# A change to a kernel

A Trainium2 kernel in Tile. Each change is traced through the code before it is run; then its result is given, and at the end why.

## The inputs

From the reference program:

~~~python
D_MODEL = 1024
BATCH = 1
SEQ = 1024
DEPTH = 2
N_MIXERS = 2
N_ATTN_LAYERS = (DEPTH + N_MIXERS - 1) // N_MIXERS
N_GMLP_LAYERS = DEPTH // N_MIXERS
HEAD_DIM = 64
N_HEADS = D_MODEL // HEAD_DIM
N_KV_HEADS = N_HEADS // 4
KV_GROUP = N_HEADS // N_KV_HEADS
Q_WIDTH = N_HEADS * HEAD_DIM
KV_WIDTH = N_KV_HEADS * HEAD_DIM
QKV_WIDTH = Q_WIDTH + 2 * KV_WIDTH
Q_BLOCK = 128
ROPE_THETA = 10000.0
ROPE_PAIRS_AXIS = HEAD_DIM // 4
GRID_W = 64
GMLP_FFN = 6 * D_MODEL
GMLP_HALF = GMLP_FFN // 2
GMLP_CHUNK = 128
GMLP_GROUPS = 16
GMLP_GROUP_WIDTH = GMLP_HALF // GMLP_GROUPS
MLP_HIDDEN = 4 * D_MODEL
N_MOD = 6
EPS = 1e-6
kernel_name = "hybrid_gqa_gmlp_adaln_encoder"
_drawn_inputs = setup_inputs
def setup_inputs(seed: int = 0) -> dict:
    key = jax.random.key(seed)
    ks = jax.random.split(key, 20)
    def nrm(k, shape, scale):
        return jax.random.normal(k, shape, jnp.float32) * scale
    return {
        "x": nrm(ks[0], (BATCH, SEQ, D_MODEL), 1.0),
        "c": nrm(ks[1], (BATCH, D_MODEL), 1.0),
        "ada_w": nrm(ks[2], (DEPTH, D_MODEL, N_MOD * D_MODEL), 0.5 * D_MODEL ** -0.5),
        "ada_b": nrm(ks[3], (DEPTH, N_MOD * D_MODEL), 0.01),
        "norm1_g": 1.0 + nrm(ks[4], (DEPTH, D_MODEL), 0.05),
        "norm2_g": 1.0 + nrm(ks[5], (DEPTH, D_MODEL), 0.05),
        "attn_w_qkv": nrm(ks[6], (N_ATTN_LAYERS, D_MODEL, QKV_WIDTH), D_MODEL ** -0.5),
        "attn_q_norm_g": 1.0 + nrm(ks[7], (N_ATTN_LAYERS, HEAD_DIM), 0.05),
        "attn_k_norm_g": 1.0 + nrm(ks[8], (N_ATTN_LAYERS, HEAD_DIM), 0.05),
        "attn_w_o": nrm(ks[9], (N_ATTN_LAYERS, Q_WIDTH, D_MODEL), Q_WIDTH ** -0.5),
        "gmlp_w_in": nrm(ks[10], (N_GMLP_LAYERS, D_MODEL, GMLP_FFN), D_MODEL ** -0.5),
        "gmlp_b_in": nrm(ks[11], (N_GMLP_LAYERS, GMLP_FFN), 0.01),
        "gmlp_ln_g": 1.0 + nrm(ks[12], (N_GMLP_LAYERS, GMLP_HALF), 0.05),
        "gmlp_ln_b": nrm(ks[13], (N_GMLP_LAYERS, GMLP_HALF), 0.01),
        "gmlp_w_s": nrm(ks[14], (N_GMLP_LAYERS, GMLP_GROUPS, GMLP_CHUNK, GMLP_CHUNK), GMLP_CHUNK ** -0.5),
        "gmlp_b_s": 1.0 + nrm(ks[15], (N_GMLP_LAYERS, GMLP_GROUPS, GMLP_CHUNK), 0.05),
        "gmlp_w_out": nrm(ks[16], (N_GMLP_LAYERS, GMLP_HALF, D_MODEL), GMLP_HALF ** -0.5),
        "mlp_w_in": nrm(ks[17], (DEPTH, D_MODEL, MLP_HIDDEN), D_MODEL ** -0.5),
        "mlp_w_out": nrm(ks[18], (DEPTH, MLP_HIDDEN, D_MODEL), MLP_HIDDEN ** -0.5),
    }
def setup_inputs(seed=0):
    import zlib
    import numpy as np
    out = dict(_drawn_inputs(seed))
    spreads = {}
    factors = {'norm1_g': 3.169,
     'attn_q_norm_g': 8.0,
     'attn_k_norm_g': 8.0,
     'gmlp_b_in': 8.0,
     'gmlp_ln_g': 5.684,
     'gmlp_ln_b': 48.039,
     'gmlp_b_s': 5.513}
    for name, (base, spread) in spreads.items():
        noise = np.random.default_rng([zlib.crc32(name.encode()), seed]).standard_normal(out[name].shape)
        drawn = base * np.exp(spread * noise) if base else spread * noise
        out[name] = __import__('jax').numpy.asarray(drawn.astype(out[name].dtype))
    for name, factor in factors.items():
        out[name] = (out[name] * factor).astype(out[name].dtype)
    return out
~~~

## The kernel

This version passes the check below. Parts that the changes do not touch are left out, as marked.

~~~python
import math
from contextlib import ExitStack
import numpy as np
import concourse.bass as bass
import concourse.tile as tile
from concourse import mybir
from concourse._compat import with_exitstack
from concourse.masks import make_identity
F32 = mybir.dt.float32
F32R = mybir.dt.float32r
AF = mybir.ActivationFunctionType
ALU = mybir.AluOpType
AX = mybir.AxisListType
PSUM = bass.MemoryType.PSUM
P = 128
D = 1024
KT = 8
SEQ = 1024
HALF = 512
NH = 16
NKV = 4
HD = 64
EPS = 1e-6
CB = 512
INS = (
    "xT", "cond", "condc", "ada", "adan", "ada_b", "ng", "wqkv", "qkg", "wo", "wu", "wv", "bu", "bv",
    "lng", "lnb", "ws", "bs", "wgo", "wi", "wm", "rope", "sel",
)
@with_exitstack
def encoder_kernel(ctx: ExitStack, tc: tile.TileContext, t: dict, out: bass.AP):
    nc = tc.nc
    V, S, G, T = nc.vector, nc.scalar, nc.gpsimd, nc.tensor
    const = ctx.enter_context(tc.tile_pool(name="const", bufs=1))
    small = ctx.enter_context(tc.tile_pool(name="small", bufs=3))
    mem = ctx.enter_context(tc.tile_pool(name="mem", bufs=1))
    uid = [0]
    def nm(s):
        uid[0] += 1
        return f"{s}_{uid[0]}"
    def pin(ins):
        tc.keep_in_program_order(ins)
    def slot(dt=F32, shape=(P, 512)):
        return mem.tile(list(shape), dt, tag="t", name=nm("t"), bufs=SLOTS["t"])
    def xslot(dt=F32):
        return mem.tile([P, 512], dt, tag="x", name=nm("x"), bufs=SLOTS["x"])
    part = {}
    def cut(n):
        if part:
            part["es"].close()
        es = ExitStack()
        part.update(es=es, n=n, pool=es.enter_context(tc.tile_pool(name=nm("part"), bufs=1)))
    def cwide(dt=F32, shape=(1024,)):
        return part["pool"].tile([P] + list(shape), dt, tag="c", name=nm("c"), bufs=4)
    def cslot(dt=F32):
        return part["pool"].tile([P, 512], dt, tag="c", name=nm("c"), bufs=8)
    def wide(tag, dt=F32, shape=(1024,)):
        if tag == "c":
            return cwide(dt, shape)
        return mem.tile([P] + list(shape), dt, tag=tag, name=nm(tag), bufs=SLOTS[tag])
    def f32(ap):
        return ap.bitcast(F32)
    ident = const.tile([P, P], F32, name="ident")
    make_identity(nc, ident)
    identr = const.tile([P, P], F32R, name="identr")
    V.tensor_copy(identr, ident)
    ones = const.tile([P, P], F32, name="ones")
    V.memset(ones, 1.0)
    epst = const.tile([P, 1], F32, name="epst")
    V.memset(epst, EPS)
    kw = (KT, P)
    plan = [(("wo", m), kw) for m in (*range(KT), *range(WA))]
    issued = []
    def issue_w():
        key, shape = plan[len(issued)]
        raw = wide("w", F32, shape)
        src = t[key[0]]
        for i in key[1:]:
            src = src[i]
        nc.sync.dma_start(raw, src)
        hi = wide("s", F32R, shape)
        lo = wide("s", F32R, shape)
        S.copy(hi, raw)
        G.tensor_tensor(lo, raw, f32(hi), ALU.subtract)
        issued.append((key, hi, lo))
    used = [0]
    def load_w(*key):
        i = used[0]
        used[0] += 1
        while len(issued) < min(i + 1 + AHEAD, len(plan)):
            issue_w()
        k, hi, lo = issued[i]
        issued[i] = None
        assert k == key, (k, key)
        return hi, lo
    mod = const.tile([P, 2, 6, KT], F32, name="mod")
    adab = const.tile([P, 2, 6, KT], F32, name="adab")
    condc = const.tile([P, KT], F32, name="condc")
    ng = const.tile([P, 2, 2, KT], F32, name="ng")
    amod = const.tile([P, 2, 2, KT], F32, name="amod")
    cond = []
    def mod_load(layer, j, k, tag="w", late=True):
        raw = wide(tag)
        ld = nc.sync.dma_start(raw, t["ada"][layer, j * KT + k])
        if tag == "w" and late:
            pin(ld)
        acc = mod[:, layer, j, k : k + 1]
        ins = V.scalar_tensor_tensor(raw, raw, 1.0, cond[0], ALU.mult, ALU.mult, accum_out=acc)
        if late:
            pin(ins)
        V.tensor_tensor(acc, acc, adab[:, layer, j, k : k + 1], ALU.add)
    def mod_scale(layer, which, k):
        V.scalar_tensor_tensor(amod[:, layer, which, k : k + 1], mod[:, layer, 3 * which + 1, k : k + 1],
                               1.0, ng[:, layer, which, k : k + 1], ALU.add, ALU.mult)
    pending = [(0, j, k) for j in (2, 4, 3, 5) for k in range(KT)]
    pending += [(1, j, k) for j in (3, 5) for k in range(KT)]
    class Slabs:
        def __init__(self, groups):
            self.load = [(g, dt) for g in groups for dt in range(KT)]
            self.work = list(self.load)
            self.raw, self.acc, self.ends, self.n = {}, {}, [], 0
        def ahead(self, n):
            while self.load and len(self.raw) < n:
                g, dt = self.load.pop(0)
                self.raw[(g, dt)] = wide("w")
                nc.sync.dma_start(self.raw[(g, dt)], t["adan"][g[0], g[1], dt])
        def step(self, bank, go):
            self.n += 1
            if self.ends and self.n >= self.ends[0][0]:
                self.end(self.ends.pop(0)[1], bank)
            if not go or not self.work:
                return
            self.ahead(3)
            g, dt = self.work.pop(0)
            raw = self.raw.pop((g, dt))
            if dt == 0:
                self.acc[g] = wide("s")
                pin(G.tensor_scalar(self.acc[g], raw, condc[:, 0:1], None, ALU.mult))
            else:
                pin(G.tensor_scalar(raw, raw, condc[:, dt : dt + 1], None, ALU.mult))
                pin(G.tensor_tensor(self.acc[g], self.acc[g], raw, ALU.add))
            if dt == KT - 1:
                self.ends.append((self.n + 3, g))
        def end(self, g, bank):
            layer, j = g
            acc = self.acc.pop(g)
            ps = bank("am")[:, :KT]
            for k in range(KT):
                pin(T.matmul(ps[:, k : k + 1], acc[:, k * P : (k + 1) * P], ones[:, 0:1], start=True, stop=True))
            V.tensor_tensor(mod[:, layer, j], ps, adab[:, layer, j], ALU.add)
            if j in (1, 4):
                which = j // 3
                V.scalar_tensor_tensor(amod[:, layer, which], mod[:, layer, j], 1.0, ng[:, layer, which],
                                       ALU.add, ALU.mult)
    slabs = Slabs([(1, 1), (1, 0), (1, 2), (1, 4)])
    def mods(n, tag="w"):
        for _ in range(min(n, len(pending))):
            layer, j, k = pending.pop(0)
            mod_load(layer, j, k, tag)
            if j in (1, 4):
                mod_scale(layer, j // 3, k)
    def rsqrt_small(ms, n):
        sd = small.tile([P, n], F32, tag="sd", name=nm("sd"))
        S.activation(sd, ms, AF.Sqrt)
        y = small.tile([P, n], F32, tag="y", name=nm("y"))
        V.reciprocal(y, sd)
        e = small.tile([P, n], F32, tag="e", name=nm("e"))
        V.tensor_tensor(e, y, y, ALU.mult)
        V.tensor_tensor(e, e, ms, ALU.mult)
        V.tensor_scalar(e, e, -0.5, 1.5, ALU.mult, ALU.add)
        r = small.tile([P, n], F32, tag="r", name=nm("r"))
        V.tensor_tensor(r, y, e, ALU.mult)
        return r
    class SquareSum:
        def __init__(self):
            self.acc = None
        def add(self, xk, eng=V):
            sq = slot()
            S.activation(sq, xk, AF.Square)
            if self.acc is None:
                self.acc = sq
            else:
                eng.tensor_tensor(self.acc, self.acc, sq, ALU.add)
    def norm_rstd(sqs, bank):
        return norm_rb(norm_ss(sqs, bank), bank)
    def norm_ss(sqs, bank):
        acc = sqs.acc
        ps = bank("ss")[:, :4]
        for j in range(4):
            T.matmul(ps[:, j : j + 1], acc[:, j * P : (j + 1) * P], ones[:, 0:1], start=True, stop=True)
        ms = small.tile([P, 4], F32, tag="ms", name=nm("ms"))
        V.tensor_scalar(ms, ps, 1.0 / D, EPS, ALU.mult, ALU.add)
        r = rsqrt_small(ms, 4)
        dg = slot()
        for j in range(4):
            V.tensor_scalar_mul(dg[:, j * P : (j + 1) * P], ident, r[:, j : j + 1])
        return dg
    def norm_rb(dg, bank):
        ps = bank("rb")
        T.matmul(ps, ones, dg, start=True, stop=True)
        rb = slot()
        S.copy(rb, ps)
        return rb
    def norm_u(xk, layer, which, k, rb):
        u = slot()
        V.scalar_tensor_tensor(u, xk, amod[:, layer, which, k : k + 1], rb, ALU.mult, ALU.mult)
        return u
    def norm_hl(u, layer, which, k):
        sh = mod[:, layer, 3 * which, k : k + 1]
        hi = slot(F32R)
        S.activation(hi, u, AF.Identity, bias=sh)
        lo = slot(F32R)
        V.scalar_tensor_tensor(lo, u, sh, f32(hi), ALU.add, ALU.subtract)
        return hi, lo
    def norm_apply(xt, layer, which, rb):
        us, hs = [], []
        for k in range(KT + 1):
            if k < KT:
                us.append(norm_u(xt[k], layer, which, k, rb))
            if k:
                hs.append(norm_hl(us[k - 1], layer, which, k - 1))
        return hs
    def split(src, eng=None):
        hi, lo = slot(F32R), slot(F32R)
        S.copy(hi, src)
        (eng or V).tensor_tensor(lo, src, f32(hi), ALU.subtract)
        return hi, lo
    def norm_h(xk, layer, which, k, rb, eng):
        u = slot()
        eng.tensor_tensor(u, xk, rb, ALU.mult)
        S.activation(u, u, AF.Identity, scale=amod[:, layer, which, k : k + 1],
                     bias=mod[:, layer, 3 * which, k : k + 1])
        return u
    def forms_a(xt, layer, which, rb):
        f = {"raw": {}}
        def step(k):
            if k < KT:
                f["raw"][k] = norm_h(xt[k], layer, which, k, rb, G if k in NA else V)
            if k:
                f[("1" if k < 5 else "2", (k - 1) % 4)] = split(f["raw"][k - 1])
        f["todo"] = [lambda k=k: step(k) for k in range(KT + 1)]
        return f
    def more(f, n=1, left=0):
        while f["todo"] and (n > 0 or (left is not None and len(f["todo"]) > left)):
            f["todo"].pop(0)()
            n -= 1
    def forms_b(f, xt, layer, which, rb, order):
        raw = f.pop("raw")
        src = {q: [None] * 4 for q in "345678"}
        src["4"] = [raw[kt + 4] for kt in range(4)]
        b12, b22, t3 = src["5"], src["3"], src["7"]
        def h(kt):
            b12[kt] = norm_h(xt[kt], layer, which, kt, rb, G if kt in NB[which] else V)
            b22[kt] = norm_h(xt[kt + 4], layer, which, kt + 4, rb, G if kt + 4 in NB[which] else V)
        def forms(kt):
            if kt == 0:
                h(0)
            if kt < 3:
                h(kt + 1)
            b11, b21 = raw.pop(kt), raw.pop(kt + 4)
            t3[kt], t2 = slot(), slot()
            V.tensor_tensor(t3[kt], b22[kt], b12[kt], ALU.subtract)
            V.tensor_tensor(t2, b11, t3[kt], ALU.add)
            f[("6", kt)] = split(t2)
            G.tensor_tensor(b12[kt], b12[kt], b11, ALU.subtract)
            G.tensor_tensor(b21, b21, t2, ALU.subtract)
        def later(q):
            for kt in range(4):
                f[(q, kt)] = split(src[q][kt])
                src[q][kt] = None
        return [lambda kt=kt: forms(kt) for kt in range(4)] + [lambda q=q: later(q) for q in order]
    def winograd(wsrc, npair, f, sink, first=0, hook=None):
        kept = min(first, 2)
        loads = [2 * p for p in range(kept)] + [2 * p + 1 for p in range(kept)]
        loads += list(range(2 * kept, 2 * npair))
        raws = {}
        passing = {}
        def load():
            if loads:
                m = loads.pop(0)
                raws[m] = wide("w")
                nc.sync.dma_start(raws[m], wsrc(m))
        def load_passing(q, p):
            if kept <= p < first and q in "12":
                passing[(q, p)] = slot()
                i = 4 * int(q) - 4
                nc.sync.dma_start(passing[(q, p)], wsrc(2 * p)[:, i : i + 4])
        units = [(q, p) for q in "12" for p in range(first)]
        early = len(units)
        for p in range(npair):
            units += [(q, p) for q in ("65473" if p < first else "1265473")]
        sf = {}
        def half(p, q):
            i = int(q[1]) - 1
            return raws[2 * p + int(q[0]) - 1][:, i * 512 : (i + 1) * 512]
        def prep(i):
            q, p = units[i]
            if i + TA < early:
                load_passing(*units[i + TA])
            if (q, p) in passing:
                sf[(q, p)] = split(passing.pop((q, p)))
                return
            w_ = wide("s", F32R)
            hi, lo = w_[:, :512], w_[:, 512:]
            sf[(q, p)] = hi, lo
            src = half(p, {"1": "11", "2": "12", "6": "11", "5": "21", "4": "22", "7": "22", "3": "12"}[q])
            e = G if i < IG else V
            if q == "6":
                a11, a21, a22 = (half(p, c) for c in ("11", "21", "22"))
                e.tensor_tensor(a21, a21, a22, ALU.add)
                e.tensor_tensor(a11, a21, a11, ALU.subtract)
            elif q == "4":
                a12 = half(p, "12")
                e.tensor_tensor(a12, a12, half(p, "11"), ALU.subtract)
            elif q == "7":
                e.tensor_tensor(src, src, half(p, "11"), ALU.subtract)
            S.copy(hi, src)
            V.tensor_tensor(lo, src, f32(hi), ALU.subtract)
            if q == "3":
                for m in (2 * p, 2 * p + 1):
                    del raws[m]
                    load()
        c1, c3 = {}, {}
        def run(q, p):
            hi, lo = sf.pop((q, p))
            ps = (bank_y if q in "257" else bank_x)("w" + q)
            for kt in range(4):
                th, tl = f[(q, kt)]
                a = slice(kt * P, (kt + 1) * P)
                T.matmul(ps, hi[:, a], th, start=kt == 0, stop=False)
                T.matmul(ps, hi[:, a], tl, start=False, stop=False)
                T.matmul(ps, lo[:, a], th, start=False, stop=kt == 3)
            if q == "1":
                c1[p] = cslot()
                S.copy(c1[p], ps)
            elif q == "2":
                c = cslot()
                V.tensor_tensor(c, ps, c1[p], ALU.add)
                sink(c, 2 * p, 0)
            elif q == "6":
                V.tensor_tensor(c1[p], ps, c1[p], ALU.add)
            elif q == "5":
                c3[p] = cslot()
                V.tensor_tensor(c3[p], ps, c1[p], ALU.add)
            elif q == "4":
                V.tensor_tensor(c1[p], ps, c1[p], ALU.add)
            elif q == "7":
                c = c1.pop(p)
                V.tensor_tensor(c, ps, c, ALU.add)
                sink(c, 2 * p + 1, 0)
                c = cslot()
                V.tensor_tensor(c, ps, c3[p], ALU.add)
                sink(c, 2 * p + 1, 1)
            elif q == "3":
                c = c3.pop(p)
                V.tensor_tensor(c, ps, c, ALU.add)
                sink(c, 2 * p, 1)
        for _ in range(4):
            load()
        for u in units[:TA]:
            load_passing(*u)
        for i in range(LA):
            prep(i)
        for i in range(len(units)):
            if i + LA < len(units):
                prep(i + LA)
            if early and i in (0, early // 2):
                more(f, 0, 4 if i == 0 else 0)
            run(*units[i])
            if hook:
                hook(i)
    cut(4)
    def load_x(hf, k):
        x_ = xslot()
        nc.sync.dma_start(x_, t["xT"][k * P : (k + 1) * P, hf * HALF : (hf + 1) * HALF])
        return x_
    p_x = ctx.enter_context(tc.tile_pool(name="p_x", bufs=4, space=PSUM))
    def bank_x(s, shape=(P, 512), dt=F32):
        return p_x.tile(list(shape), dt, tag="mm", name=nm(s))
    def bank_y(s, shape=(P, 512), dt=F32):
        return p_y.tile(list(shape), dt, tag="mm", name=nm(s))
    rowsum = const.tile([P, 8, NH], F32, name="rowsum")
    es_a = ctx.enter_context(ExitStack())
    ps_s = es_a.enter_context(tc.tile_pool(name="ps_s", bufs=2, space=PSUM))
    def bank_s(s, shape=(P, 512), dt=F32):
        return ps_s.tile([P, SEQ], dt, tag="s", name=nm(s))[: shape[0], : shape[1]]
# ... lines 386 to 389 left out
    if True:
        wq = {}
        def qkv_w(cb, kp, eng, keep=False):
            raw = wide("c", F32, (2, CB))
            nc.sync.dma_start(raw, t["wqkv"][cb, kp])
            for i in range(2):
                if not keep:
                    hi, lo = slot(F32R), slot(F32R)
                else:
                    hl = wide("s" if kp < 2 else "w", F32R)
                    hi, lo = hl[:, :CB], hl[:, CB:]
                S.copy(hi, raw[:, i])
                eng.tensor_tensor(lo, raw[:, i], f32(hi), ALU.subtract)
                wq[(cb, 2 * kp + i)] = (hi, lo)
        def qkv_mm(cb, kp, ps, hp):
            for i in range(2):
                k = 2 * kp + i
                wh, wl = wq[(cb, k)]
                for j in range(4):
                    hh = hp[k][0][:, j * P : (j + 1) * P]
                    hl = hp[k][1][:, j * P : (j + 1) * P]
                    T.matmul(ps[j], hh, wh, start=k == 0, stop=False)
                    T.matmul(ps[j], hh, wl, start=False, stop=False)
                    T.matmul(ps[j], hl, wh, start=False, stop=k == KT - 1)
        def banks(y):
            if not y:
                return [bank_x("qkv") for _ in range(4)]
            r = []
            for _ in range(2):
                b = ps_s.tile([P, SEQ], F32, tag="s", name=nm("qkv"))
                r += [b[:, :512], b[:, 512:]]
            return r
        def k_copies(ps):
            raws = []
            for jj in range(2):
                raw = slot()
                for i in range(2):
                    S.copy(raw[:, i * 256 : (i + 1) * 256], ps[2 * jj + i][:, :256])
                raws.append(raw)
            return raws
        def q_copies(ps):
            raws = []
            for j in range(4):
                raw = slot()
                S.copy(raw, ps[j])
                raws.append(raw)
            return raws
        def values(hf, ps):
            for j in range(4):
                v_ = slot(F32R)
                vv = v_.rearrange("p (g s d) -> p g s d", g=NKV, s=2)
                pv = ps[j][:, 256:].rearrange("p (g d) -> p g d", g=NKV)
                S.copy(vv[:, :, 0], pv)
                pin(V.tensor_tensor(vv[:, :, 1], pv, f32(vv[:, :, 0]), ALU.subtract))
                vt[hf * 4 + j] = v_
        def heads(ap, nt=1):
            return ap.rearrange("p (t h d) -> p t h d", t=nt, d=HD)
        def qk_sums(src):
            ss = small.tile([P, len(src), 8], F32, tag="qss", name=nm("qss"))
            for j in range(len(src)):
                sq = slot()
                S.activation(sq, src[j], AF.Square)
                V.tensor_reduce(ss[:, j], sq.rearrange("p (h d) -> p h d", d=HD), AX.X, ALU.add)
            return ss
        def qk_rope(src, i, tt, nt=1):
            def tab(s, a, n):
                c = rt[i][s][:, tt * HD : (tt + nt) * HD].rearrange("p (t d) -> p t d", t=nt)[:, :, a : a + n]
                return c.unsqueeze(2).broadcast_to([P, nt, 8 // nt, n])
            dst, t2 = slot(), slot()
            xv, tv = heads(src, nt), heads(t2, nt)
            V.tensor_tensor(heads(dst, nt), xv, tab(0, 0, HD), ALU.mult)
            for a, b in ((0, 32), (32, 0)):
                V.tensor_tensor(tv[:, :, :, a : a + 32], xv[:, :, :, b : b + 32], tab(1, a, 32), ALU.mult)
            G.tensor_tensor(dst, dst, t2, ALU.add)
            return dst
        def qk_rstd(ss):
            ms = ss.rearrange("p a b -> p (a b)")
            V.tensor_scalar(ms, ms, 1.0 / HD, EPS, ALU.mult, ALU.add)
            return rsqrt_small(ms, ms.shape[1])
        def q_sums(src):
            return qk_rstd(qk_sums(src))
        def qk_scale(dst, r, j):
            h8 = dst.rearrange("p (h d) -> p h d", d=HD)
            G.tensor_tensor(h8, h8, r[:, j * 8 : (j + 1) * 8].unsqueeze(2).broadcast_to([P, 8, HD]), ALU.mult)
        def q_rope(hf, cb, src, r, js):
            for j in js:
                d = qk_rope(src[j], 0, hf * 4 + j)
                qk_scale(d, r, j)
                qn[(hf * 4 + j, cb - 1)] = d
        def k_rows(hf, src):
            kd = [qk_rope(src[j], 1, hf * 4 + 2 * j, 2) for j in range(2)]
            r = qk_rstd(qk_sums(src))
            for j in range(2):
                qk_scale(kd[j], r, j)
            return kd
        def k_split(kd):
            kk = []
            for j in range(4):
                kh, kl = slot(F32R), slot(F32R)
                src = heads(kd[j // 2], 2)[:, j % 2].unsqueeze(2).broadcast_to([P, NKV, 2, HD])
                hv = kh.rearrange("p (g s d) -> p g s d", g=NKV, s=2)
                S.copy(hv, src)
                V.tensor_tensor(kl.rearrange("p (g s d) -> p g s d", g=NKV, s=2), src, f32(hv), ALU.subtract)
                kk.append((kh, kl))
            return kk
        def kstacks(hf, kk, bank):
            for g in range(NKV):
                for s in range(2):
                    pt = bank("kt", dt=F32R)
                    for j in range(4):
                        T.transpose(pt[:, j * P : (j + 1) * P], kk[j][s][:, g * P : (g + 1) * P], identr)
                    d_ = xslot(F32R)
                    S.copy(d_, f32(pt))
                    kst[(g, hf, s)] = d_
# ... lines 504 to 522 left out
        def first_h(kp):
            us = []
            for k in (2 * kp, 2 * kp + 1):
                tag = "w" if kp < SW else "c"
                mod_load(0, 1, k, tag, False)
                mod_scale(0, 0, k)
                mod_load(0, 0, k, tag, False)
            for k in (2 * kp, 2 * kp + 1):
                us.append(norm_u(xs[k], 0, 0, k, rb))
            for i in range(2):
                hs.append(norm_hl(us[i], 0, 0, 2 * kp + i))
        rt = []
        def tables():
# ... lines 536 to 539 left out
            for i in range(2):
                for s in range(2):
                    nc.sync.dma_start(gb[:, (2 * i + s) * HD : (2 * i + s + 1) * HD],
                                      t["qkg"][i, s : s + 1].broadcast_to([P, HD]))
            for i in range(2):
                row = []
                for s in range(2):
                    r_ = slot()
                    g_ = gb[:, (2 * i + s) * HD : (2 * i + s + 1) * HD]
                    V.scalar_tensor_tensor(
                        r_.rearrange("p (a d) -> p a d", d=HD),
                        cs[s].rearrange("p (a d) -> p a d", d=HD),
                        0.125 if i == 0 else 1.0,
                        g_.unsqueeze(1).broadcast_to([P, 8, HD]), ALU.mult, ALU.mult)
                    row.append(r_)
                rt.append(row)
# ... lines 556 to 627 left out
        q_rope(1, 1, r1, rr, (0, 1))
    x = [[None] * KT, [None] * KT]
    on = {}
    sel = []
    ot = {}
    rT = {}
    def load_sel():
        for i in range(2):
            raw, s_ = slot(F32, (32, 512)), slot(F32R, (32, 512))
            nc.sync.dma_start(raw, t["sel"][:, i * 512 : (i + 1) * 512])
            V.tensor_copy(s_, raw)
            sel.append(s_)
    def wo_sums(hf):
        ri = small.tile([P, 4, NH], F32, tag="ri", name=nm("ri"), bufs=1)
        V.reciprocal(ri, rowsum[:, 4 * hf : 4 * hf + 4])
        rs = small.tile([P, 4, 2, NH], F32R, tag="rs", name=nm("rs"), bufs=1)
        V.tensor_copy(rs[:, :, 0], ri)
        V.tensor_tensor(rs[:, :, 1], ri, f32(rs[:, :, 0]), ALU.subtract)
        pt = bank_x("rt", (32, 512), F32R)
        for j in range(4):
            T.transpose(pt[:, j * P : (j + 1) * P], rs[:, j].rearrange("p s h -> p (s h)"), identr)
        rT[hf] = slot(F32R, (32, 512))
        S.copy(rT[hf], f32(pt))
    def wo_prep(hf, dt):
        pb = bank_x("bc")
        T.matmul(pb, sel[dt // 4][:, (dt % 4) * P : (dt % 4 + 1) * P], rT[hf], start=True, stop=True)
        o_ = ot.pop((dt, hf))
        V.tensor_tensor(o_, o_, pb, ALU.mult)
        hi, lo = slot(F32R), slot(F32R)
        S.copy(hi, o_)
        (G, V)[hf].tensor_tensor(lo, o_, f32(hi), ALU.subtract)
        on[(dt, hf)] = (hi, lo)
    def wo_mm(m, halves, bank):
        wh, wl = load_w("wo", m)
        ps = {hf: bank("wo") for hf in halves}
        for hf in halves:
            for k in range(KT):
                hi, lo = on[(k, hf)]
                T.matmul(ps[hf], wh[:, k], hi, start=k == 0, stop=False)
                T.matmul(ps[hf], wh[:, k], lo, start=False, stop=False)
                T.matmul(ps[hf], wl[:, k], hi, start=False, stop=k == KT - 1)
        for hf in halves:
            V.scalar_tensor_tensor(x[hf][m], ps[hf], mod[:, 0, 2, m : m + 1], x[hf][m], ALU.mult, ALU.add)
            (sqA, sqB)[hf].add(x[hf][m])
    sqA, sqB = SquareSum(), SquareSum()
    with ExitStack() as es:
        def q_stage(qq, g):
            qh = []
            for j in range(2):
                q_ = qn[(2 * qq + j, g // 2)]
                src = q_[:, (g % 2) * 256 : (g % 2) * 256 + 256].rearrange("p (h d) -> p h d", h=4)
                d_ = slot(F32R)
                dv = d_.rearrange("p (h s d) -> p h s d", h=4, s=2)
                G.tensor_copy(dv[:, :, 0], src)
                G.tensor_tensor(dv[:, :, 1], src, f32(dv[:, :, 0]), ALU.subtract)
                qh.append(d_)
            return qh
        def q_trans(qh, hp, qst, bank=bank_x):
            pt = bank("qt", dt=F32R)
            for h in range(2):
                for j in range(2):
                    pin(T.transpose(pt[:, (2 * h + j) * P : (2 * h + j + 1) * P],
                                    qh[j][:, (2 * hp + h) * P : (2 * hp + h + 1) * P], identr))
            d_ = slot(F32R)
            pin(S.copy(d_, f32(pt)))
            qst.append(d_)
        class Unit:
            pass
        def s_stage(u, j):
            ps = ps_s.tile([P, SEQ], F32, tag="s", name=nm("s"))
            lhs = u.qst[u.h4 // 2][:, ((u.h4 % 2) * 2 + j) * P : ((u.h4 % 2) * 2 + j + 1) * P]
            for sh in range(2):
                for s in range(2):
                    pin(T.matmul(ps[:, sh * 512 : (sh + 1) * 512], lhs, kst[(u.g, sh, s)],
                                 start=s == 0, stop=s == 1))
            mx = small.tile([P, 1], F32, tag="mx", name=nm("mx"))
            pin(V.tensor_reduce(mx, ps, AX.X, ALU.max, negate=True))
            u.s.append((ps, mx))
        def e_stage(u, j):
            ps, mx = u.s[j]
            p_ = wide("c")
            pin(S.activation(p_, ps, AF.Exp, bias=mx,
                             accum_out=rowsum[:, 2 * u.qq + j, u.head : u.head + 1]))
            u.p.append(p_)
        def t_stage(u, sp):
            pt = bank_x("t")
            for s in range(2):
                for j in range(2):
                    pin(T.transpose(pt[:, (2 * s + j) * P : (2 * s + j + 1) * P],
                                    u.p[j][:, (2 * sp + s) * P : (2 * sp + s + 1) * P], ident))
            hi = slot(F32R)
            pin(S.copy(hi, pt))
            u.t.append((pt, hi))
        def h_stage(u, sp):
            pt, hi = u.t[sp]
            lo = slot(F32R)
            pin(V.tensor_tensor(lo, pt, f32(hi), ALU.subtract))
            u.pt.append((hi, lo))
# ... lines 726 to 746 left out
        def f_stage(u, _):
            dst, src = u.fin
            pin(G.tensor_tensor(dst, src, dst, ALU.add))
# ... lines 750 to 779 left out
        for i in range(nu + 2):
            u0 = units[i] if i < nu else None
            u1 = units[i - 1] if 0 < i <= nu else None
            u2 = units[i - 2] if i > 1 else None
            if u0:
                if i % 4 == 0:
# ... lines 786 to 817 left out
    p_y = ctx.enter_context(tc.tile_pool(name="p_y", bufs=4, space=PSUM))
    dram = ctx.enter_context(tc.tile_pool(name="dram", bufs=1, space=bass.MemoryType.DRAM))
    class Out:
        def __init__(self, wsrc, forms, nblk, gate):
            self.wsrc, self.forms, self.nblk, self.gate = wsrc, forms, nblk, gate
            self.n = 28 * nblk
            self.tail = 8 * nblk
            self.w, self.raw, self.f, self.sf, self.acc, self.ps = {}, {}, {}, {}, {}, {}
            last = nblk - 1
            self.units = [(b, q, p) for b in range(nblk) for q in "12647" for p in range(4)]
            self.units += [(b, q, p) for q in "53" for b in (last, *range(last)) for p in range(4)]
            self.kept = {(b, q, p): dram.tile([P, 512], F32, name=nm("wf"))
                         for b in range(last) for q in "53" for p in range(4)}
            todo = []
            def at(i, fn, *args):
                todo.append((max(i, -OUT_PRE), len(todo), fn, args))
            for i, (b, q, p) in enumerate(self.units):
                if q == "1":
                    at(i - LO - LW, self.load_w, b, "11", p)
                elif q == "2":
                    at(i - LO - (LW if b else LW2), self.load_w, b, "22", p)
                    if p % 2 == 0:
                        at(i - LO - LW, self.load_w2, b, "12", p // 2)
                        at(i - LO - (LW if b else LW2), self.load_w2, b, "21", p // 2)
                elif q in "53" and b < last:
                    at(i - LO - LK, self.load_kept, b, q, p)
            for i in range(0, self.n, 4):
                for kt in range(4):
                    at(i + kt - FS - FA, self.load_f, self.units[i][:2] + (kt,))
            for i in range(0, self.n, 4):
                for kt in range(4):
                    at(i + kt - FS, self.split_f, self.units[i][:2] + (kt,))
            for i in range(self.n):
                at(i - LO, self.prep, i)
            self.todo = sorted(todo, key=lambda e: e[:2])
        def ahead(self, i):
            while self.todo and self.todo[0][0] <= i:
                _, _, fn, args = self.todo.pop(0)
                fn(*args)
        def load_w(self, b, c, p):
            a = slot()
            nc.sync.dma_start(a, self.wsrc[b, int(c[0]) - 1, int(c[1]) - 1, p // 2][:, p % 2])
            self.w[(b, c, p)] = a
        def load_w2(self, b, c, s):
            a = wide("wc"[b == self.nblk - 1], F32, (2, 512))
            nc.sync.dma_start(a, self.wsrc[b, int(c[0]) - 1, int(c[1]) - 1, s])
            for i in range(2):
                self.w[(b, c, 2 * s + i)] = a[:, i]
        def load_kept(self, *k):
            self.w[k] = slot()
            nc.sync.dma_start(self.w[k], self.kept[k])
        def keep(self, b, q, p, a):
            if b < self.nblk - 1:
                nc.sync.dma_start(self.kept[(b, q, p)], a)
            else:
                self.w[(b, q, p)] = a
        def load_f(self, k):
            b, q, kt = k
            self.raw[k] = slot()
            nc.sync.dma_start(self.raw[k], self.forms[4 * b + kt][q])
        def split_f(self, k):
            self.f[k] = split(self.raw.pop(k))
        def prep(self, i):
# ... lines 881 to 897 left out
            V.tensor_tensor(lo, src, f32(hi), ALU.subtract)
        def run(self, hook=None, done=None):
            for i in range(self.n):
                self.ahead(i)
# ... lines 902 to 924 left out
        def add(self, hf, j, p, v):
            m = 2 * p + j
            V.scalar_tensor_tensor(x[hf][m], v, self.gate[:, m : m + 1], x[hf][m], ALU.mult, ALU.add)
        def take(self, i, b, q, p, ps, done):
            acc = self.acc
            def add(hf, j, v):
                self.add(hf, j, p, v)
# ... lines 932 to 966 left out
    OUT_FORMS = "1234567"
    def spread(tiles, dst, spare, eng):
        b11, b12, b21, b22 = (tiles[a] for a in ((0, 0), (0, 1), (1, 0), (1, 1)))
        t3 = spare()
        eng.tensor_tensor(t3, b22, b12, ALU.subtract)
        eng.tensor_tensor(b12, b12, b11, ALU.subtract)
        eng.tensor_tensor(b11, b22, b12, ALU.subtract)
        eng.tensor_tensor(b21, b21, b11, ALU.subtract)
        return [lambda: nc.sync.dma_start(dst["7"], t3), lambda: nc.sync.dma_start(dst["5"], b12),
                lambda: nc.sync.dma_start(dst["6"], b11), lambda: nc.sync.dma_start(dst["4"], b21)]
    def early(q):
        return {(0, 0): "1", (1, 0): "2", (1, 1): "3"}.get(q)
    def forms_dram(n):
        return [{q: dram.tile([P, 512], F32, name=nm("hf")) for q in OUT_FORMS} for _ in range(n)]
    xd = [[dram.tile([P, 512], F32, name=nm("xd")) for _ in range(KT)] for _ in range(2)]
    def spill(hf, ks=range(KT)):
        for k in ks:
            pin(nc.sync.dma_start(xd[hf][k], x[hf][k]))
    def load_xs(hf, odd):
        for k in range(odd, KT, 2):
            x[hf][k] = xslot()
            nc.sync.dma_start(x[hf][k], xd[hf][k])
    XL = {-1: (0, 0), 2: (0, 1), 6: (1, 0), 10: (1, 1)}
    class Halves:
        def __init__(self, todo):
            self.todo, self.raw, self.part = list(todo), [], {}
        def start(self):
            self.cond = [xslot(), xslot()]
            for h in range(2):
                pin(nc.sync.dma_start(self.cond[h], t["cond"][:, h * 512 : (h + 1) * 512].broadcast_to([P, 512])))
        def silu(self):
            for h in range(2):
                pin(S.activation(self.cond[h], self.cond[h], AF.Silu))
        def load(self):
            if self.todo:
                layer, j, k = self.todo.pop(0)
                raw = [xslot(), xslot()]
                for h in range(2):
                    pin(nc.sync.dma_start(raw[h], t["ada"][layer, j * KT + k][:, h * 512 : (h + 1) * 512]))
                self.raw.append((layer, j, k, raw))
        def step(self):
# ... lines 1008 to 1011 left out
            if k == 0:
                self.part[j] = small.tile([P, 2, KT], F32, tag="half", name=nm("half"), bufs=2)
            part = self.part[j]
            for h in range(2):
                pin(V.scalar_tensor_tensor(raw[h], raw[h], 1.0, self.cond[h], ALU.mult, ALU.mult,
                                           accum_out=part[:, h, k : k + 1]))
            if k == KT - 1:
                V.tensor_tensor(part[:, 0], part[:, 0], part[:, 1], ALU.add)
                V.tensor_tensor(mod[:, layer, j], part[:, 0], adab[:, layer, j], ALU.add)
    def mlp(layer, f, sqB, done, hook):
# ... lines 1022 to 1043 left out
        rest = []
        halves = None if layer else Halves(pending)
        def at(i):
            more(f, RW, None)
            if halves:
                h = i - HB - 12
# ... lines 1050 to 1071 left out
        def at_out(i):
            if i == CUT:
                cut(4)
            if halves and i in XL:
                load_xs(*XL[i])
            if hook and i >= out_.n - out_.tail:
                hook(i - out_.n + out_.tail)
# ... lines 1079 to 1092 left out
    for m in range(WA):
# ... lines 1094 to 1098 left out
        if m:
            more(fA, RQ, None)
    cond.clear()
    bu = const.tile([P, 24], F32, name="bu")
    lng = const.tile([P, 24], F32, name="lng")
    lnb = const.tile([P, 24], F32, name="lnb")
# ... lines 1105 to 1109 left out
    def add_sq(hf, m):
        sq[hf].add(x[hf][m], V if hf else G)
    def norm_hook(layer, which, bank):
        dg = []
        def hook(m):
            if m == HK:
                dg.append(norm_ss(sq[0], bank))
                sq[0] = SquareSum()
            elif m == HK + 2:
                fg.append(forms_a(x[0], layer, which, norm_rb(dg[0], bank)))
                more(fg[-1], 1, None)
            elif m > HK + 2:
                more(fg[-1], m % 2, None)
        return hook
    mlp(0, fA, sqB, add_sq, norm_hook(1, 0, bank_y))
# ... lines 1125 to 1133 left out
    vd = [[dram.tile([2, P, 2, 256], F32, name=nm("vd")) for _ in range(4)] for _ in range(6)]
    st = small.tile([P, 8, 6, 6], F32, tag="st", name="st", bufs=1)
    def wino_v(f, hook):
        raws = {}
        def load(p, i, half):
            odd = p % 2
            for kp in (2 * half, 2 * half + 1):
                tag = "wc"[i ^ (odd and i != half)]
                raws[(p, i, kp)] = wide(tag)
                nc.sync.dma_start(raws[(p, i, kp)].rearrange("p (i c) -> p i c", i=2), t["wv"][2 * p + i, kp])
        def half(p, q, kt):
            i, h = int(q[0]) - 1, int(q[1]) - 1
            return raws[(p, i, 2 * h + kt // 2)][:, (kt % 2) * CB : (kt % 2 + 1) * CB]
# ... lines 1147 to 1164 left out
        def sink(c, cb, tt):
            S.activation(c, c, AF.Gelu)
            nc.scalar.dma_start(vd[cb][tt // 2][:, :, tt % 2].rearrange("e p c -> p e c"),
                                c.rearrange("p (e c) -> p e c", e=2))
            stats.append(lambda: V.bn_stats(st[:, tt, cb], c))
        cur = {}
        stats = []
        def done(p, q, ps):
            if q == "1":
                cur["b"] = [xslot(), xslot()]
                for i in range(2):
                    cb = 2 * p + i
                    nc.sync.dma_start(cur["b"][i], t["bv"][:, cb * CB : (cb + 1) * CB].broadcast_to([P, CB]))
                G.tensor_tensor(cur["b"][1], cur["b"][1], cur["b"][0], ALU.subtract)
                cur["l"] = [xslot() for _ in range(4)]
# ... lines 1180 to 1236 left out
    def consts_load(i):
        for a, src in ((ws, t["ws"][:, i * 512 : (i + 1) * 512]),
                       (bb, t["bs"][:, i * 512 : (i + 1) * 512].broadcast_to([P, 512]))):
            a[i] = xslot()
            nc.sync.dma_start(a[i], src)
    def consts(i):
        ps = bank_y("rs")
        T.matmul(ps, ones, ws[i], start=True, stop=True)
        tiles = [xslot(), xslot()]
        for ct in range(6 * i, 6 * i + 6):
            bt[ct] = tiles[(ct % 6) // 4][:, (ct % 6 % 4) * P : (ct % 6 % 4 + 1) * P]
            for g, a, n in pieces[ct]:
                V.scalar_tensor_tensor(
                    bt[ct][a : a + n], ps[a : a + n, (g % 4) * P : (g % 4 + 1) * P], lnb[a : a + n, ct : ct + 1],
                    bb[i][a : a + n, (g % 4) * P : (g % 4 + 1) * P], ALU.mult, ALU.add)
    def gmlp(f, sqB, done, hook):
        rest = []
        def at(i):
            more(f, RW, None)
            if i == HBV:
                spill(0)
                rest.append(norm_ss(sqB, bank_y))
            elif i == HBV + 1:
                rest[:] = forms_b(f, x[1], 1, 0, norm_rb(rest[0], bank_y), "7543")
            elif i > HBV and rest and (i <= HBV + 5 or i % 2):
                rest.pop(0)()
                if len(rest) == 4:
                    spill(1)
# ... lines 1265 to 1267 left out
        mv = small.tile([P, 8, 2], F32, tag="mv", name=nm("mv"), bufs=1)
        for j in range(8):
            V.bn_aggr(mv[:, j], st[:, j].rearrange("p a b -> p (a b)"))
        ms = small.tile([P, 8], F32, tag="ms", name=nm("ms"))
        V.tensor_scalar(ms, mv[:, :, 1], EPS, None, ALU.add)
        r = rsqrt_small(ms, 8)
        nmr = small.tile([P, 8], F32, tag="nmr", name=nm("nmr"))
        V.scalar_tensor_tensor(nmr, mv[:, :, 0], -1.0, r, ALU.mult, ALU.mult)
        uv = forms_dram(12)
        out_ = Out(t["wgo"], uv, 3, mod[:, 1, 2])
        us, vs, mixed, stores = {}, {}, {}, []
        def sink(c, m, hf):
            S.activation(c, c, AF.Gelu, bias=bu[:, m : m + 1])
            us[(m, hf)] = c
        def load_v(p):
            vs[p] = []
            for jj in range(4):
                v_ = xslot().rearrange("p (j c) -> p j c", j=2)
                nc.sync.dma_start(v_, vd[p // 2][jj][p % 2])
                vs[p].append(v_)
        def norm_v(p, j):
            v_ = vs[p][j // 2][:, j % 2]
            S.activation(v_, v_, AF.Identity, scale=r[:, j : j + 1], bias=nmr[:, j : j + 1])
        def mix(ct, hf):
# ... lines 1292 to 1299 left out
            V.scalar_tensor_tensor(
                w_.rearrange("p (n q) -> p n q", n=4), ps.rearrange("p (n q) -> p n q", n=4),
                lng[:, ct : ct + 1], bt[ct].unsqueeze(1).broadcast_to([P, 4, P]), ALU.mult, ALU.add)
            mixed[(ct, hf)] = w_
        def times(p, j, hf):
            w_ = mixed[(2 * p + j, hf)]
            (G if (j, hf) in TG else V).tensor_tensor(w_, w_, us.pop((2 * p + j, hf)), ALU.mult)
            q = early((j, hf))
            if q:
                stores.append(lambda: nc.sync.dma_start(uv[p][q], w_))
        def spread_uv(p):
            tiles = {(j, hf): mixed.pop((2 * p + j, hf)) for j in range(2) for hf in range(2)}
            while stores:
                stores.pop(0)()
            stores.extend(spread(tiles, uv[p], xslot, G))
        order = ((0, 0), (1, 0), (1, 1), (0, 1))
        steps = []
        def at(i, fn, *args):
            steps.append((i, len(steps), fn, args))
# ... lines 1319 to 1331 left out
        def upto(i):
            while steps and steps[0][0] <= i:
                _, _, fn, args = steps.pop(0)
                fn(*args)
        n = 12 * 7
        def at_u(i):
            upto(i)
            if stores:
                stores.pop(0)()
            out_.ahead(i - n)
# ... lines 1342 to 1347 left out
        def at_out(i):
            if i == CUT:
                cut(4)
            if i in XL:
                load_xs(*XL[i])
            if i >= out_.n - out_.tail:
                hook(i - out_.n + out_.tail)
# ... lines 1355 to 1358 left out
    def store(hf, m):
        nc.sync.dma_start(out[m * P : (m + 1) * P, hf * HALF : (hf + 1) * HALF], x[hf][m])
    mlp(1, fg[1], sq[1], store, None)
    part["es"].close()
SLOTS = {"t": 58, "x": 16, "w": 4, "s": 5}
AHEAD = 1
LA = 3
LAV = 3
SD = 9
TA = 3
FIRST = 6
OUT_PRE = 6
FS = 5
FA = 3
LO = 3
TG = ((0, 0), (1, 0), (1, 1), (0, 1))
CUT = 8
MX = 4
LW = 5
IG = 30
SW = 3
WA = 6
LW2 = 2
HK = 3
LK = 4
HB = 2
HBV = 2
WO_AT = 53
MODS = 32
RQ = 3
RW = 2
NA = (7,)
NB = ((3, 7), (3, 7))
WOM = (0, 2, 1, 1, 2, 3, 4, 1)
PREP = ((0, 1, 2), (3, 4, 5), (6, 7))
QM = (1, 0, 0, 1, 0, 1, 3, 2, 4, 3, 0, 1)
ORDER = "s00 v20 t10 q10 h10 t11 e00 s01 h11 t12 h12 v21 t13 e01 h13 v22 v23 q00 f20 m00"
def _pack(inp):
# ... lines 1397 to 1405 left out
    perm = np.concatenate([np.arange(0, HD, 2), np.arange(1, HD, 2)])
    hp = (np.arange(20)[:, None] * HD + perm[None]).reshape(-1)
    w = a["attn_w_qkv"][0]
    wq, wk, wv = w[:, hp[:1024]], w[:, hp[1024:1280]], w[:, 1280:]
# ... lines 1410 to 1432 left out
    inv = (10000.0 ** (-np.arange(16, dtype=np.float32) / np.float32(16))).astype(np.float32)
    ang = np.concatenate([row[:, None] * inv, col[:, None] * inv], -1).astype(np.float64)
    cos, sin = np.cos(ang), np.sin(ang)
    rope = np.stack([np.concatenate([cos, cos], -1), np.concatenate([-sin, sin], -1)]).astype(np.float32)
# ... lines 1437 to 1444 left out
def kernel(**inputs):
# ... lines 1446 to 1450 left out
    for k, v in t.items():
        arrays[f"in_{k}_dram"] = v
        aps[k] = nc.dram_tensor(f"in_{k}_dram", v.shape, mybir.dt.from_np(v.dtype), kind="ExternalInput").ap()
    out = nc.dram_tensor("out_0_dram", (D, SEQ), F32, kind="ExternalOutput").ap()
# ... lines 1455 to 1457 left out
    got = r.results[0]["out_0_dram"]
    return np.ascontiguousarray(np.asarray(got).T)[None]
~~~

## The check

Each version is built for the chip and then run in the instruction-level simulator with its race detector on. The run must end, and the outputs must be finite and agree with the reference within bounds. A version can fail by a data race, a semaphore race, a deadlock, NaN or inf, wrong values, a read of memory that it has not written, or a refusal by the build. The simulator fills memory that was never written with NaN and refuses most reads of bytes that still belong to an earlier tile. Tile gives a tile its slot at its first write; tiles of one tag take their slots in the order in which the code first writes them, while other ready work may be reordered; a deadlock over slots is found when the kernel is built.

## Change 1, to the kernel above

~~~diff
--- before.py
+++ after.py
@@ -159,16 +159,8 @@
             if j in (1, 4):
                 mod_scale(layer, j // 3, k)
     def rsqrt_small(ms, n):
-        sd = small.tile([P, n], F32, tag="sd", name=nm("sd"))
-        S.activation(sd, ms, AF.Sqrt)
-        y = small.tile([P, n], F32, tag="y", name=nm("y"))
-        V.reciprocal(y, sd)
-        e = small.tile([P, n], F32, tag="e", name=nm("e"))
-        V.tensor_tensor(e, y, y, ALU.mult)
-        V.tensor_tensor(e, e, ms, ALU.mult)
-        V.tensor_scalar(e, e, -0.5, 1.5, ALU.mult, ALU.add)
         r = small.tile([P, n], F32, tag="r", name=nm("r"))
-        V.tensor_tensor(r, y, e, ALU.mult)
+        G.tensor_scalar(r, ms, -0.5, None, ALU.pow)
         return r
     class SquareSum:
         def __init__(self):
~~~

### Trace

1. The diff has one hunk, in `rsqrt_small(ms, n)`. It removes the tiles `sd`, `y` and `e` of pool `small` (tags "sd", "y", "e", three slots each), one ScalarE `Sqrt`, one VectorE `reciprocal` and four VectorE arithmetic instructions. It adds `G.tensor_scalar(r, ms, -0.5, None, ALU.pow)`, which writes `r` (tag "r", `[P, n]`, F32) from `ms`. No PSUM bank, DRAM tensor or hand-made semaphore is named.

2. Callers and shapes. `norm_ss` passes `ms` of `[P, 4]`, tag "ms", with n = 4. `qk_rstd` passes `ss.rearrange("p a b -> p (a b)")`, tag "qss": `k_rows` hands two sources, so n = 16, and `q_sums` hands four, so n = 32. `gmlp` passes `[P, 8]`, tag "ms". The output shape `[P, n]` equals the input shape every time.

3. Is the operand memory legal for GpSimd? `ms` and `r` come from `small`, whose `tile_pool` names no space and is therefore SBUF. In `norm_ss` the PSUM operand `ps` is read by `V.tensor_scalar(ms, ps, 1.0 / D, EPS, ...)`, which stays on VectorE. GpSimd touches no PSUM here.

4. Is the instruction form known on this engine? `G.tensor_scalar(self.acc[g], raw, condc[:, 0:1], None, ALU.mult)` has the same four-argument shape, and `V.tensor_scalar(ms, mv[:, :, 1], EPS, None, ALU.add)` has an immediate with None. What differs is `ALU.pow` on GpSimd. The Trainium skill does not list which ALU operations GpSimd takes, nor any accuracy for pow. A refusal cannot be derived from the printed lines; this remains an open risk.

5. Values. The removed code computed y = 1/sqrt(ms), then one Newton step y·(1.5 − 0.5·ms·y²), which is ms^(−1/2). The new line computes ms^(−0.5). Same quantity. The Newton step was needed because the `Sqrt` table is loose (the skill's ScalarE page gives it a 65536 ULP budget); a direct power in FP32 leaves no such table error to repair.

6. Can the base be zero or negative? In `norm_ss`, ms = sum of squares / 1024 + 1e-6. In `qk_rstd`, ms = sum / 64 + 1e-6. In `gmlp`, ms = variance + 1e-6. All are positive, so pow yields a finite value, at most about 1000. With x drawn at unit scale, ms is near 1 for the first norm.

7. Is `ms` fully written before the read? n = 4 is covered by `V.tensor_scalar(ms, ps, ...)` over `[P, 4]`. For qss, `V.tensor_reduce(ss[:, j], ...)` runs for j over `len(src)`, eight columns each: j = 0 fills 0..7, j = 1 fills 8..15, j = 3 fills 24..31; the following in-place `V.tensor_scalar` covers all. In `gmlp`, eight columns come from `mv[:, :, 1]`.

8. Ordering. The writer is VectorE, the new reader is GpSimd. Tile tracks the RAW dependency on `ms` and emits the semaphore. Readers of `r`: `V.tensor_scalar_mul(dg..., r[:, j : j + 1])`, `G.tensor_tensor(h8, h8, r[...]...)` in `qk_scale`, `V.scalar_tensor_tensor(nmr, ..., r, ...)` and `S.activation(..., scale=r[:, j : j + 1])`. The G-to-G pair keeps each partition on the same Q7 core, since `[P, n]` maps partition to partition; in any case Tile tracks it.

9. Slots. Could removing three tags close a cycle? "r" was allocated once per call before and still is, with the same three slots and the same later readers. "ms" and "qss" formerly had their last read in a V instruction; now it is the GpSimd one, issued at the same place. Space only shrinks.

10. Can the new position in the GpSimd queue deadlock against pinned GpSimd work such as `f_stage` or `Slabs.step`? The new line is not pinned. Its only inputs are `ms` and a free "r" slot. Earlier "r" users finish through `qk_scale` on G, traced earlier than any fourth allocation's need in the printed calls. The attention schedule lines are partly left out and are not guessed at.

11. Table side: removing `Sqrt` removes activations, and the remaining functions still get their loads. No later instruction read `sd`, `y` or `e`; all three were local to the function.

12. Weighing: no race, unwritten read or wrong formula appears. The riskiest access is GpSimd reading `ms` just written by VectorE, closed by Tile's tracked dependency on that tile. The remaining doubt is support for pow on GpSimd, a build refusal if absent. The forecast is that the version passes.

Verdict before the run: it passes the check (chance of passing: 83 in 100).

### Result

The version was refused by the build.

~~~text
AssertionError: tensor_scalar on nc.gpsimd: op0=pow and op1=bypass must each be one of bypass, add, subtract, mult, max, min, is_equal, is_gt, is_ge, is_le, is_lt, the Pool engine's TENSOR_SCALAR op set (neuron-cc: NCC_IXCG966 "Instruction engine check failed (Pool)"; a bit-vector op pair is a Vector-engine-only form there, NCC_IBIR766). not_equal and the bit-vector ops run on nc.vector.tensor_scalar; divide, pow, mod and abs_max on neither engine's tensor_scalar
  line 513, in encoder_kernel: rb = norm_rstd(sq0, bank_x)
  line 176, in norm_rstd: return norm_rb(norm_ss(sqs, bank), bank)
  line 184, in norm_ss: r = rsqrt_small(ms, 4)
  line 163, in rsqrt_small: G.tensor_scalar(r, ms, -0.5, None, ALU.pow)
~~~

## Why change 1 failed

Another version passed the same check. Against the failing version:

~~~diff
--- before.py
+++ after.py
@@ -67,6 +67,8 @@
     V.memset(ones, 1.0)
     epst = const.tile([P, 1], F32, name="epst")
     V.memset(epst, EPS)
+    mhalf = const.tile([P, 1], F32, name="mhalf")
+    V.memset(mhalf, -0.5)
     kw = (KT, P)
     plan = [(("wo", m), kw) for m in (*range(KT), *range(WA))]
     issued = []
@@ -160,7 +162,7 @@
                 mod_scale(layer, j // 3, k)
     def rsqrt_small(ms, n):
         r = small.tile([P, n], F32, tag="r", name=nm("r"))
-        G.tensor_scalar(r, ms, -0.5, None, ALU.pow)
+        G.tensor_tensor(r, ms, mhalf.broadcast_to([P, n]), ALU.pow)
         return r
     class SquareSum:
         def __init__(self):
~~~

The cause is the operation, not the data. `G.tensor_scalar(r, ms, -0.5, None, ALU.pow)` gives op0=pow and op1=bypass. The message says both ops must be in the Pool engine's TENSOR_SCALAR set: bypass, add, subtract, mult, max, min and the comparisons is_equal, is_gt, is_ge, is_le, is_lt. bypass is in that set and pow is not. The rule comes from the message; the code alone does not state it. The message adds that pow is on "neither engine's tensor_scalar", so VectorE's `tensor_scalar` would not take it either.

The build stops at the first call met, from `norm_rstd(sq0, bank_x)` through `norm_ss` with n = 4, before any scheduling or value matters.

The repair keeps GpSimd and pow but changes the instruction: `G.tensor_tensor(r, ms, mhalf.broadcast_to([P, n]), ALU.pow)`. The exponent becomes a second tensor operand, a `[P, 1]` SBUF constant written by `V.memset(mhalf, -0.5)` and repeated over n columns. The tensor_scalar set therefore no longer applies. The passing run shows that the build accepts pow in this form and that the values agree. That is a legal instruction in place of a refused one, so the fault is removed, not hidden.

On a chip. The build refuses this version, so no program exists and nothing reaches a chip.

The trace in hindsight. Step 4 reached the deciding place: "What differs is `ALU.pow` on GpSimd." It then left the matter as "an open risk", step 12 forecast a pass, and the verdict put it at 83. Its "four-argument shape" is also a miscount: both `tensor_scalar` calls pass five arguments, and the older one takes a `[P, 1]` operand where the new one takes an immediate. The assumption was that an operand form already used on the engine, `G.tensor_scalar(self.acc[g], raw, condc[:, 0:1], None, ALU.mult)`, vouches for a new operation in that form. It vouches only for mult. In the printed code the `tensor_scalar` operations are mult and add, on GpSimd only mult, and pow appears nowhere else. That showed the operation had no precedent, though not that it was illegal.

Step 10 speaks of a "fourth allocation's need" for "r", but forms no count of live `r` tiles, and its statement that earlier users finish through `qk_scale` omits the `norm_ss` and `gmlp` readers. Step 5's equality of formulas is sound in exact arithmetic, and the passing version computes the same power. Step 11 is correct that nothing later read `sd`, `y` or `e`.

To carry over. When a change puts a new ALU operation into `tensor_scalar` on GpSimd, check that operation against the Pool engine's set for that very instruction; mult passing in the same form does not cover pow. The same operation can be refused in `tensor_scalar` and accepted in `tensor_tensor`.
